# A change to a kernel

A Trainium2 kernel in Tile. Each change is traced through the code before it is run; then its result is given, and at the end why.

## The inputs

From the reference program:

~~~python
D_MODEL = 1024
BATCH = 1
SEQ = 1024
DEPTH = 1
CHUNK = 64
EPS = 1e-6
GLA_HEADS = 4
GLA_DK = 128
GLA_DV = 128
GLA_LOWRANK = 16
GLA_TAU = 16.0
GLA_QK = GLA_HEADS * GLA_DK
GLA_V = GLA_HEADS * GLA_DV
SGU_GROUPS = 4
SGU_GROUP_DIM = 128
SGU_BLOCK = 128
SGU_W = SGU_GROUPS * SGU_GROUP_DIM
PEER_HEADS = 8
PEER_DKEY = 256
PEER_NKEYS = 128
PEER_TOPK = 16
PEER_EXPERTS = PEER_NKEYS * PEER_NKEYS
PEER_TOKEN_BLOCK = 128
IN_COLS = (GLA_QK, GLA_QK, GLA_V, GLA_V, GLA_LOWRANK, SGU_W, SGU_W, D_MODEL, D_MODEL)
IN_WIDTH = sum(IN_COLS)
kernel_name = "hybrid_gla_sgu_peer_block"
_drawn_inputs = setup_inputs
def setup_inputs(seed: int = 0) -> dict:
    key = jax.random.key(seed)
    ks = jax.random.split(key, 24)
    f32 = jnp.float32
    L, D = DEPTH, D_MODEL
    nrm = lambda k, shape, scale: jax.random.normal(k, shape, f32) * scale
    return {
        "x": jax.random.normal(ks[0], (BATCH, SEQ, D), f32),
        "norm1_g": 1.0 + nrm(ks[1], (L, D), 0.02),
        "w_in": nrm(ks[2], (L, D, IN_WIDTH), D ** -0.5),
        "w_gate_up": nrm(ks[3], (L, GLA_LOWRANK, GLA_QK), GLA_LOWRANK ** -0.5),
        "b_gate": 1.0 + nrm(ks[4], (L, GLA_QK), 0.1),
        "gla_norm_g": 1.0 + nrm(ks[5], (L, GLA_V), 0.02),
        "sgu_ln_g": 1.0 + nrm(ks[6], (L, SGU_W), 0.02),
        "sgu_ln_b": nrm(ks[7], (L, SGU_W), 0.02),
        "sgu_w": nrm(ks[8], (L, SGU_GROUPS, SGU_BLOCK, SGU_BLOCK), 0.5 * SGU_BLOCK ** -0.5),
        "sgu_b": 1.0 + nrm(ks[9], (L, SGU_GROUPS, SGU_BLOCK), 0.02),
        "w_branch_a": nrm(ks[10], (L, GLA_V, D), GLA_V ** -0.5),
        "w_branch_b": nrm(ks[11], (L, SGU_W, D), SGU_W ** -0.5),
        "w_out": nrm(ks[12], (L, D, D), D ** -0.5),
        "norm2_g": 1.0 + nrm(ks[13], (L, D), 0.02),
        "peer_wq": nrm(ks[14], (L, D, PEER_HEADS * PEER_DKEY), D ** -0.5),
        "peer_k1": nrm(ks[15], (L, PEER_NKEYS, PEER_DKEY // 2), (PEER_DKEY // 2) ** -0.5),
        "peer_k2": nrm(ks[16], (L, PEER_NKEYS, PEER_DKEY // 2), (PEER_DKEY // 2) ** -0.5),
        "peer_u": nrm(ks[17], (L, PEER_EXPERTS, D), D ** -0.5),
        "peer_v": nrm(ks[18], (L, PEER_EXPERTS, D), PEER_HEADS ** -0.5),
        "final_g": 1.0 + nrm(ks[19], (D,), 0.02),
    }
def setup_inputs(seed=0):
    import zlib
    import numpy as np
    out = dict(_drawn_inputs(seed))
    spreads = {}
    factors = {'gla_norm_g': 64.664,
     'sgu_ln_g': 140.776,
     'sgu_ln_b': 138.804,
     'sgu_b': 65.345,
     'final_g': 22.737,
     'norm2_g': 20.09}
    for name, (base, spread) in spreads.items():
        noise = np.random.default_rng([zlib.crc32(name.encode()), seed]).standard_normal(out[name].shape)
        drawn = base * np.exp(spread * noise) if base else spread * noise
        out[name] = __import__('jax').numpy.asarray(drawn.astype(out[name].dtype))
    for name, factor in factors.items():
        out[name] = (out[name] * factor).astype(out[name].dtype)
    return out
~~~

## The kernel

This version passes the check below. Parts that the changes do not touch are left out, as marked.

~~~python
from contextlib import ExitStack
import concourse.bass as bass
import concourse.tile as tile
from concourse import mybir
from concourse.masks import make_identity
from concourse._compat import with_exitstack
F32 = mybir.dt.float32
F32R = mybir.dt.float32r
BF16 = mybir.dt.bfloat16
I32 = mybir.dt.int32
U32 = mybir.dt.uint32
AF = mybir.ActivationFunctionType
ALU = mybir.AluOpType
AX = mybir.AxisListType
SYNC = mybir.DependencyInfo(mybir.DependencyClass.Sync, mybir.DependencyReason.DATA)
NOSYNC = mybir.DependencyInfo(mybir.DependencyClass.NoSync, mybir.DependencyReason.DATA)
PSUM = bass.MemoryType.PSUM
DRAM = bass.MemoryType.DRAM
P = 128
T = 1024
D = 1024
DC = D // P
NBLK = T // P
EPS = 1e-6
HEADS = 8
TOPK = 16
HK = HEADS * TOPK
NEG = -3.0e38
GROUPS = ("gg", "ggd", "ddd")
HEAD = 72
GI = 4
GT = 32
G2 = 4
GVB = 6
RAWB = {"h": 3, "u": 2, "v": 2}
GUB = 5
GUX = 4
WZB = 2
ARB = 2
UAHEAD = (4, 2)
VAHEAD = 2
ROWV = (1, 3)
WRB = 2
TGB = 5
GAHEAD = 2
RATE_TOPK = 0.55
RATE_TOPK2 = 1.4
RATE_U = (0.35, 0.7, 0.65)
RATE_V = (0.2, 0.4, 0.3)
RATE_R = (0.25, 0.65)
RATE_G = 1.0
SCRATCH = 4096
RECTS = ((0, 1, 16), (1, 3, 8), (4, 4, 4), (8, 8, 1))
NCAND = sum(na * nb for _, na, nb in RECTS)
CH_SV, CH_K, CH_V, CH_R, CH_SU, CH_Q, CH_GA, CH_GB = 0, 4, 8, 12, 16, 20, 24, 32
@with_exitstack
def block_kernel(ctx: ExitStack, tc: tile.TileContext, a, out):
    nc = tc.nc
    kinds = "".join(GROUPS)
    DB = [b for b in range(NBLK) if kinds[b] == "d"]
    GB = [b for b in range(NBLK) if kinds[b] == "g"]
    ROWS = [GB[n] for n in ROWV]
    NB = len(DB)
    TB = NB * P
    const = ctx.enter_context(tc.tile_pool(name="const", bufs=1))
    keep = ctx.enter_context(tc.tile_pool(name="keep", bufs=1))
    dram = ctx.enter_context(tc.tile_pool(name="dram", bufs=1, space=DRAM))
    pmm = ctx.enter_context(tc.tile_pool(name="pmm", bufs=4, space=PSUM))
    gat = ctx.enter_context(tc.tile_pool(name="gat", bufs=1))
    fx0 = ctx.enter_context(ExitStack())
    pools = {"sm": fx0.enter_context(tc.tile_pool(name="psm", bufs=4, space=PSUM))}
    fr = fx0.enter_context(tc.tile_pool(name="fr", bufs=1))
    tkx = ctx.enter_context(ExitStack())
    kd = tkx.enter_context(tc.tile_pool(name="kd", bufs=1, side="right"))
    pools["gux"] = tkx.enter_context(tc.tile_pool(name="gux", bufs=1, side="right"))
    tk = tkx.enter_context(tc.tile_pool(name="tk", bufs=1, side="right"))
    ident = const.tile([P, P], F32, name="ident")
    make_identity(nc, ident)
    iota_f = const.tile([P, TOPK], BF16, name="iota_f")
    nc.gpsimd.iota(iota_f, pattern=[[1, TOPK]], base=0, channel_multiplier=0,
                   allow_small_or_imprecise_dtypes=True)
    h_d = [dram.tile([P, D], F32, name=f"h_d{b}") for b in range(NBLK)]
    n2_d = [dram.tile([P, D], F32, name=f"n2_d{b}") for b in range(NBLK)]
    s_d = [dram.tile([P, 2 * HEADS, P], F32, name=f"s_d{b}") for b in range(NBLK)]
    idx_f, ij, gate = {}, {}, {}
    for b in range(NBLK):
        if b in DB:
            ij[b] = kd.tile([P, 2, HK], F32, name=f"ij{b}")
        else:
            idx_f[b] = keep.tile([P, HK], F32, name=f"idx_f{b}")
        gate[b] = (kd if b in DB else keep).tile([P, HK], F32, name=f"gate{b}")
    g_d = {b: dram.tile([P // GT, P, P, GT], F32, name=f"g_d{b}") for b in DB}
    iota_r = const.tile([P, P], BF16, name="iota_r")
    nc.gpsimd.iota(iota_r, pattern=[[1, P]], base=0, channel_multiplier=0, allow_small_or_imprecise_dtypes=True)
    state0 = fr.tile([P, 4, P], F32, name="state", tag="state", bufs=2)
    nc.vector.memset(state0, 0.0)
    S = {"state": state0, "group": 0}
    last = {}
    def paced(ins):
        if "pe" in last:
            tc.add_manual_dep(ins.ins, last["pe"].name, SYNC, reason="pace")
        return ins.ins
    def queued(ins, engine):
        if engine in last:
            tc.add_manual_dep(ins.ins, last[engine].name, NOSYNC, reason="pace")
    def mm_ps(name):
        t = pmm.tile([P, 512], F32, name=name, tag="mm")
        return t
    def sm_ps(name):
        t = pools["sm"].tile([P, 512], F32, name=name, tag="sm")
        return t
    def rstd_of(pool, v, n, name):
        r = pool.tile([P, n], F32, name=name + "r", tag="nr", bufs=4)
        nc.vector.tensor_scalar(r.bitcast(I32), v.bitcast(I32), -0.5, float(0x5f3759df), op0=ALU.mult, op1=ALU.add)
        h = pool.tile([P, n], F32, name=name + "h", tag="nh", bufs=2)
        nc.vector.tensor_scalar(h, v, -0.5, None, op0=ALU.mult)
        q = pool.tile([P, n], F32, name=name + "q", tag="nq", bufs=2)
# ... lines 118 to 125 left out
    def var_tile(pool, n, name):
        return pool.tile([P, n], F32, name=name + "v", tag="nv", bufs=2)
    def square_half(pool, ss, x, half, junk):
        nc.scalar.activation(junk, x[:, half * 512:(half + 1) * 512], AF.Square, scale=D ** -0.5,
                             accum_out=ss[:, half:half + 1])
    def ss_tile(pool, name):
        return pool.tile([P, 2], F32, name=name + "ss", tag=name + "ss", bufs=4)
    def rstd_rows(pool, ss, name):
        v = var_tile(pool, 1, name)
        nc.vector.tensor_scalar(v, ss[:, 0:1], ss[:, 1:2], EPS, op0=ALU.add, op1=ALU.add)
        return rstd_of(pool, v, 1, name)
    def scale_rows(o, x, r, g):
        for half in range(2):
            hs = slice(half * 512, (half + 1) * 512)
            nc.vector.scalar_tensor_tensor(o[:, hs], x[:, hs], r, g[:, hs], op0=ALU.mult, op1=ALU.mult)
    def transpose_split(src, hi, lo, nch):
        for c0 in range(0, nch, 4):
            ps = sm_ps("tp")
            for c in range(4):
                nc.tensor.transpose(ps[:, c * P:(c + 1) * P], src[:, (c0 + c) * P:(c0 + c + 1) * P], ident)
            pv = ps.rearrange("p (c t) -> p c t", c=4)
            nc.scalar.activation(hi[:, c0:c0 + 4, :], pv, AF.Copy)
            nc.vector.tensor_tensor(lo[:, c0:c0 + 4, :], pv, hi[:, c0:c0 + 4, :].bitcast(F32), op=ALU.subtract)
    kT = const.tile([P, 2, P], F32, name="kT")
    wgb = fr.tile([17, 512], F32, name="wgb")
    wga = wgb
    mask = fr.tile([P, P], F32, name="mask")
# ... lines 153 to 156 left out
    ind = fr.tile([P, 2], F32, name="ind")
# ... lines 158 to 160 left out
    def bcast_row(pool, src, n, name, tag=None, bufs=1):
        t = pool.tile([P, n], F32, name=name, tag=tag or name, bufs=bufs)
        nc.sync.dma_start(t, src.to_broadcast([P, n]))
        return t
    wal = fr.tile([P, DC, 16], F32, name="wal")
    wsp = fr.tile([P, 4, P], F32, name="wsp")
    lnT = fr.tile([P, 2, 4], F32, name="lnT")
    sgb = fr.tile([P, 512], F32, name="sgb")
    gout = fr.tile([P, 512], F32, name="gout")
    def load_constants():
# ... lines 171 to 177 left out
        ones = fr.tile([P, P], F32, name="ones")
# ... lines 179 to 187 left out
    def front_all(groups, pump, after_group):
        TGM = max(len(g) for g in groups) * P
        fx = ExitStack()
        fp = fx.enter_context(tc.tile_pool(name="fp", bufs=1))
        wp = fx.enter_context(tc.tile_pool(name="wp", bufs=2))
        wk = fx.enter_context(tc.tile_pool(name="wk", bufs=2))
        def load_w(src, c0, n):
            hi = wp.tile([P, DC, n * P], F32R, name="whi", tag="whi")
            lo = wp.tile([P, DC, n * P], F32R, name="wlo", tag="wlo")
            for j in range(n):
                raw = wp.tile([P, DC, P], F32, name="wraw", tag="wraw", bufs=WRB)
                nc.sync.dma_start(raw, src[c0 + j])
                sl = slice(j * P, (j + 1) * P)
                nc.scalar.activation(hi[:, :, sl], raw, AF.Copy)
                eng = nc.gpsimd if S["group"] else nc.vector
                eng.tensor_tensor(lo[:, :, sl], raw, hi[:, :, sl].bitcast(F32), op=ALU.subtract)
            return hi, lo
        def mm3(ps, lh, ll, rh, rl, n, stop=True):
            for c in range(n):
                nc.tensor.matmul(ps, lh(c), rh(c), start=c == 0, stop=False)
                nc.tensor.matmul(ps, lh(c), rl(c), start=False, stop=False)
                mm = nc.tensor.matmul(ps, ll(c), rh(c), start=False, stop=stop and c == n - 1)
            last["pe"] = mm.ins
            pump(n * 3 * ps.shape[-1] / 2400.0)
        def pair(name, tag, n, TG):
            hi = fp.tile([P, n, TGM], F32R, name=name + "h", tag=tag + "h")
            lo = fp.tile([P, n, TGM], F32R, name=name + "l", tag=tag + "l")
            return hi[:, :, :TG], lo[:, :, :TG]
# ... lines 216 to 230 left out
        def proj_tr(G, src, c0, n, evac, m):
            mh, ml = m
            TG = G["TG"]
            for c2 in range(0, n, 2):
                hi, lo = load_w(src, c0 + c2, 2)
                for j in range(2):
                    sl = slice(j * P, (j + 1) * P)
                    ps = mm_ps("pt")
                    mm3(ps[:, :TG], lambda c: hi[:, c, sl], lambda c: lo[:, c, sl],
                        lambda c: mh[:, c, :], lambda c: ml[:, c, :], DC)
                    evac(c2 + j, ps[:, :TG])
        def per_block(G, name, tag):
            pairs = [fp.tile([P, 2, 512], F32, name=name, tag=f"{tag}{b}") for b in range(0, G["nb"], 2)]
            return [pairs[b // 2][:, b % 2, :] for b in range(G["nb"])]
        def sq():
            t = wk.tile([P, 512], BF16, name="sq", tag="sq", bufs=1)
            return t
        def norm1_load(G):
            G["kv"] = []
            xq = fp.tile([P, 1, D], F32, name="xq", tag="q")
            for b in range(G["nb"]):
                x = xq[:, b, :] if b < 1 else fp.tile([P, D], F32, name="xs", tag=f"s{2 * b - 2}")
                t0 = (G["g0"] + b) * P
                nc.sync.dma_start(x, a["x"][t0:t0 + P, :])
                G["kv"].append(x)
                if b == 0:
                    G["g1"] = bcast_row(fp, a["g1"], D, "g1", "grow")
        def norm1_rows(G, b):
            x = G["kv"][b]
            ss = ss_tile(wk, "r1")
            for half in range(2):
                square_half(wk, ss, x, half, sq())
            scale_rows(x, x, rstd_rows(wk, ss, "r1"), G["g1"])
        def norm1_tr(G):
            G["n1"] = pair("n1", "nA", DC, G["TG"])
            for b in range(G["nb"]):
                bl = slice(b * P, (b + 1) * P)
                transpose_split(G["kv"][b], G["n1"][0][:, :, bl], G["n1"][1][:, :, bl], DC)
        def sv_proj(G):
            G["sv"] = per_block(G, "sv", "s")
            proj_nat(G, a["wt"], CH_SV, lambda b, sl, ps: nc.scalar.activation(
                G["sv"][b][:, sl], ps, AF.Gelu_apprx_tanh), G["n1"])
        def sgu_block(G, b):
            sv, su, (ybh, ybl) = G["sv"][b], G["su"], G["yb"]
            st = wk.tile([P, 6], F32, name="st", tag="st")
            nc.vector.bn_stats(st, sv)
            mv = wk.tile([P, 2], F32, name="mv", tag="mv")
# ... lines 278 to 295 left out
        def decay_block(G, b):
            bl = slice(b * P, (b + 1) * P)
            zp = sm_ps("zp")
            nc.tensor.matmul(zp, G["alr"][:, bl], wga, start=True, stop=True)
            la = G["scr"][:, b, :]
            z = G["scr"][:, G["nb"] + b, :]
            nc.scalar.activation(z, zp, AF.Copy)
            nc.vector.scalar_tensor_tensor(la, z, -1.0, z, op0=ALU.mult, op1=ALU.min)
            return z, la
        def decay_ln(zl, la):
            nc.scalar.activation(la, la, AF.Exp)
            nc.scalar.activation(la, la, AF.Ln, bias=1.0)
            for z, l in zl:
                nc.vector.scalar_tensor_tensor(l, z, 0.0, l, op0=ALU.min, op1=ALU.subtract)
        def decay_rest(G, b, la):
            sp = sm_ps("sp")
            nc.tensor.matmul(sp, mask, la, start=True, stop=True)
            nc.scalar.activation(G["kd"][b], sp, AF.Exp, scale=1.0 / 16.0)
            tp = sm_ps("tot")
            for h in range(4):
                nc.tensor.matmul(tp[:, h * 2:h * 2 + 2], la[:, h * P:(h + 1) * P], ind, start=True, stop=True)
            dec = fp.tile([P, 8], F32, name="dec", tag=f"dec{b}")
            nc.scalar.activation(dec, tp[:, 0:8], AF.Exp, scale=1.0 / 16.0)
            G["dec"].append(dec)
        def state_block(G, b):
            kd, vv, dec = G["kd"][b], G["vv"][b], G["dec"][b]
            op = sm_ps("op")
            for ch in range(2):
# ... lines 324 to 328 left out
                new = fr.tile([P, 4, P], F32, name="state", tag="state", bufs=2)
# ... lines 330 to 338 left out
            ss = wk.tile([P, 4], F32, name="oss", tag="oss")
# ... lines 340 to 349 left out
        def branches(G):
            TG, nb, n1 = G["TG"], G["nb"], G["n1"]
            su = fp.tile([P, 4, TGM], F32, name="su", tag="q")
# ... lines 353 to 355 left out
            alr = fp.tile([17, TGM], F32, name="alr")
            nc.vector.memset(alr, 1.0)
            wah = wp.tile([P, DC, P], F32R, name="wah", tag="whi")
            wall = wp.tile([P, DC, P], F32R, name="wall", tag="wlo")
# ... lines 360 to 368 left out
            kvt = fp.tile([P, nb, D], F32, name="kv", tag="nBh")
            kv = [kvt[:, b, :] for b in range(nb)]
            G["scr"] = fp.tile([P, 2 * nb, 512], F32, name="scr", tag="nBl")
# ... lines 372 to 383 left out
            qT = fp.tile([P, 4, TGM], F32, name="qT", tag="q")
# ... lines 385 to 390 left out
            def r_evac(b, sl, ps):
                th = G["scr"][:, b, sl]
                nc.scalar.activation(th, ps, AF.Tanh, scale=0.5)
                rs = G["rs"][b][:, sl]
                nc.vector.scalar_tensor_tensor(rs, th, 1.0, ps, op0=ALU.add, op1=ALU.mult)
                nc.vector.tensor_tensor(rs, rs, gout[:, sl], op=ALU.mult)
# ... lines 397 to 402 left out
        def merge(G, nxt):
# ... lines 404 to 408 left out
            for c2 in range(0, DC, 2):
                tgs = {}
                for br, base in ((0, CH_GA), (1, CH_GB)):
                    def g_evac(j, ps):
                        tg = wk.tile([P, TGM], F32, name="tg", tag="tg", bufs=TGB)
                        nc.scalar.activation(tg[:, :TG], ps, AF.Tanh, scale=0.5)
                        tgs[br, j] = tg[:, :TG]
# ... lines 416 to 435 left out
            ht = [fp.tile([P, D], F32, name="ht", tag=("yah", "yal", "ybh", "ybl")[b]) for b in range(nb)]
# ... lines 437 to 442 left out
            def n2_tr(b):
                bl = slice(b * P, (b + 1) * P)
                transpose_split(ht[b], G["n2"][0][:, :, bl], G["n2"][1][:, :, bl], DC)
            for q2 in range(2):
                def o_evac(b, sl, ps):
                    hs = ht[b][:, q2 * 512 + sl.start:q2 * 512 + sl.stop]
                    nc.vector.scalar_tensor_tensor(hs, ps, 0.5, hs, op0=ALU.mult, op1=ALU.add)
                    if sl.start:
                        square_half(wk, ss[b], ht[b], q2, sq())
                    if q2 and sl.start:
                        nc.sync.dma_start(h_d[G["g0"] + b], ht[b])
                        scale_rows(ht[b], ht[b], rstd_rows(wk, ss[b], "r2"), g2)
                        nc.sync.dma_start(n2_d[G["g0"] + b], ht[b])
                        if not nxt and b:
                            n2_tr(b - 1)
# ... lines 458 to 463 left out
        def queries(G):
            TG, nb = G["TG"], G["nb"]
            late = []
            def scores():
                c, qp = late.pop(0)
                G["heads"] = (c + 1) // 2
                sps = sm_ps("sps")
                for b in range(nb):
                    nc.tensor.matmul(sps[:, b * P:(b + 1) * P], qp[:, b * P:(b + 1) * P], kT[:, c % 2, :],
                                     start=True, stop=True)
                sc = wk.tile([P, TGM], F32, name="sc", tag="tg", bufs=TGB)
                nc.scalar.activation(sc[:, :TG], sps[:, :TG], AF.Copy)
                for b in range(nb):
                    nc.sync.dma_start(s_d[G["g0"] + b][:, c, :], sc[:, b * P:(b + 1) * P])
            def q_evac(c, ps):
                qp = wk.tile([P, TGM], F32, name="qp", tag="tg", bufs=TGB)
                nc.scalar.activation(qp[:, :TG], ps, AF.Copy)
                if late:
                    scores()
                late.append((c, qp))
            proj_tr(G, a["wq"], 0, 2 * HEADS, q_evac, G["n2"])
            scores()
        Gs, g0 = [], 0
# ... lines 487 to 503 left out
    def top16(v, ix, s):
        n = s.shape[-1]
        nc.vector.max(v[:, 0:8], s)
        nc.vector.max_index(ix[:, 0:8], v[:, 0:8], s)
        s2 = tk.tile([P, P], F32, name="s2")
        nc.vector.match_replace(out=s2[:, :n], in_to_replace=v[:, 0:8], in_values=s, imm_value=NEG)
        nc.vector.max(v[:, 8:16], s2[:, :n])
        nc.vector.max_index(ix[:, 8:16], v[:, 8:16], s2[:, :n])
    def topk_steps(b, G):
        vals = tk.tile([P, HK], F32, name="vals")
        pos = tk.tile([P, HK], U32, name="pos")
        ix = tk.tile([P, 2, HK], U32, name="ix")
        xi = tk.tile([P, 2, HK], BF16, name="xi")
        ab = tk.tile([P, 2, HK], BF16, name="ab")
        yz = ij[b] if b in DB else tk.tile([P, 2, HK], F32, name="yz")
        sm = tk.tile([P, HEADS], F32, name="sm")
        rc = tk.tile([P, HEADS], F32, name="rc")
        v = tk.tile([P, HEADS, 2, TOPK], F32, name="v")
        cd = tk.tile([P, HEADS, NCAND], F32, name="cd")
        for h in range(HEADS):
# ... lines 524 to 526 left out
            s = tk.tile([P, 2, P], F32, name="s")
# ... lines 528 to 561 left out
        for h0 in range(0, HEADS, nh):
            hk = slice(h0 * TOPK, (h0 + nh) * TOPK)
            for half in range(2):
                eq = tk.tile([P, TOPK, nh * TOPK], BF16, name="eq", tag="cd")
                sh = [P, TOPK, nh * TOPK]
                nc.vector.tensor_tensor(eq, ab[:, half, hk].unsqueeze(1).to_broadcast(sh),
                                        iota_f.unsqueeze(2).to_broadcast(sh), op=ALU.is_equal)
                e4 = eq.rearrange("p j (h k) -> p j h k", h=nh)
                nc.vector.tensor_tensor(e4, e4, xi[:, half, hk].rearrange("p (h j) -> p j h", h=nh).unsqueeze(3)
                                        .to_broadcast([P, TOPK, nh, TOPK]), op=ALU.mult)
                nc.vector.tensor_reduce(yz[:, half, hk], eq.rearrange("p j k -> p k j"), axis=AX.X, op=ALU.add)
                yield 3.2
        if b in GB:
            nc.vector.scalar_tensor_tensor(idx_f[b], y, float(P), z, op0=ALU.mult, op1=ALU.add)
        g = gate[b].rearrange("p (h k) -> p h k", h=HEADS)
        vb = vals.rearrange("p (h k) -> p h k", h=HEADS)
        nc.vector.tensor_tensor(g, vb, vb[:, :, 0:1].to_broadcast([P, HEADS, TOPK]), op=ALU.subtract)
        nc.scalar.activation(gate[b], gate[b], AF.Exp)
        nc.vector.tensor_reduce(sm, g, axis=AX.X, op=ALU.add)
        nc.vector.reciprocal(rc, sm)
        nc.vector.tensor_tensor(g, g, rc.unsqueeze(2).to_broadcast([P, HEADS, TOPK]), op=ALU.mult)
        decoded.add(b)
        yield 1.5
    def gate_steps(gb, b):
        while b not in decoded:
            yield WAIT
        tp = sm_ps("gtp")
        for n, src in enumerate((ij[b][:, 0, :], ij[b][:, 1, :], gate[b])):
            queued(nc.tensor.transpose(tp[:, n * P:(n + 1) * P], src, ident), "pe")
        T = gb.tile([P, 3, P], F32, name="gT")
        queued(nc.scalar.activation(T[:, 0:3, :].rearrange("p n t -> p (n t)"), tp[:, 0:3 * P], AF.Copy), "act")
        yield 1.0
        st, late = [None], []
        def product():
            q, J, W = late.pop(0)
            ps = sm_ps("gp")
            for x in range(4):
                queued(nc.tensor.matmul(ps[:, x * P:(x + 1) * P], J[:, x, :], W[:, x, :], start=True, stop=True), "pe")
            t0 = 4 * q % GT
            if t0 == 0:
                st[0] = gb.tile([P, P, GT], F32, name="gst", bufs=3)
            queued(nc.scalar.activation(st[0][:, :, t0:t0 + 4], ps.rearrange("p (t i) -> p i t", t=4), AF.Copy), "act")
            if t0 + 4 == GT:
                nc.sync.dma_start(g_d[b][4 * q // GT], st[0])
        for q in range(P // 4):
            J = gb.tile([P, 4, P], F32, name="gJ", bufs=GAHEAD + 1)
            W = gb.tile([P, 4, P], F32, name="gW", bufs=GAHEAD + 1)
            qs = slice(4 * q, 4 * q + 4)
            queued(nc.vector.tensor_tensor(J, T[:, 1, qs].unsqueeze(2).to_broadcast([P, 4, P]),
                                           iota_r.unsqueeze(1).to_broadcast([P, 4, P]), op=ALU.is_equal), "dve")
            queued(nc.vector.tensor_tensor(W, T[:, 0, qs].unsqueeze(2).to_broadcast([P, 4, P]),
                                           iota_r.unsqueeze(1).to_broadcast([P, 4, P]), op=ALU.is_equal), "dve")
            for x in range(4):
                t = 4 * q + x
                queued(nc.scalar.activation(W[:, x, :], W[:, x, :], AF.Copy, scale=T[:, 2, t:t + 1]), "act")
            late.append((q, J, W))
            if len(late) > GAHEAD:
                product()
            yield 2.3
        while late:
            product()
        yield 0
    def finish(pool, b, x, fg, junk):
        ss = ss_tile(pool, "rf")
        for half in range(2):
            square_half(pool, ss, x, half, junk[:, half * 512:(half + 1) * 512])
        scale_rows(x, x, rstd_rows(pool, ss, "rf"), fg)
        nc.sync.dma_start(out[b * P:(b + 1) * P, :], x)
    ws, iTs, iis, wz, hvs, turn = {}, {}, {}, [], {}, [0]
    def start_v(gv):
        pools["gatv"] = gv
        for r in range(WZB):
            wz.append(gv.tile([P, 4, 64], F32, name=f"wz{r}"))
            nc.gpsimd.memset(wz[r], 0.0)
    def gv_tile():
        return pools["gatv"].tile([P, D], F32, name="gv", bufs=GVB)
    def gu_tile():
        turn[0] += 1
        if "gux" in pools and turn[0] % (GUB + GUX) < GUX:
            return pools["gux"].tile([P, D], F32, name="gux", bufs=GUX)
        return gat.tile([P, D], F32, name="gu", bufs=GUB)
    def final_g():
        return bcast_row(pools["gatv"], a["gf"], D, "fg", "gv", GVB)
    def gather_steps():
        def u_steps(b):
            while b not in decoded:
                yield WAIT
            ii = gat.tile([P, HK], I32, name="ii", bufs=2)
            nc.vector.tensor_copy(ii, idx_f[b])
            n2 = gat.tile([P, D], F32, name="gn2")
            nc.sync.dma_start(n2, n2_d[b])
            hv = hvs[b] = gat.tile([P, HK], F32, name="hv", bufs=4)
            us = []
            def dot():
                u, k = us.pop(0)
                queued(nc.vector.scalar_tensor_tensor(u, u, 1.0, n2, op0=ALU.mult, op1=ALU.mult,
                                                      accum_out=hv[:, k:k + 1]), "dve")
            def flush():
                while us:
                    dot()
            S["flush"] = flush
            iis[b] = ii
            for k in range(HK):
                u = gu_tile()
                paced(nc.gpsimd.indirect_dma_start(out=u, out_offset=None, in_=a["pu"],
                                                   in_offset=bass.IndirectOffsetOnAxis(ap=ii[:, k:k + 1], axis=0)))
                us.append((u, k))
                if len(us) > UAHEAD["gux" not in pools]:
                    dot()
                yield 1.4
            while us:
                dot()
            ws[b] = None
            yield 0
        def weights_of(b):
            gv = pools["gatv"]
            w = gv.tile([P, HK], F32, name="w", bufs=2)
            nc.scalar.activation(w, hvs[b], AF.Gelu_apprx_tanh)
            nc.vector.tensor_tensor(w, w, gate[b], op=ALU.mult)
            ws[b] = w
            if b in ROWS:
                return
            tp = mm_ps("wtp")
            queued(nc.tensor.transpose(tp[:, 0:P], idx_f[b], ident), "pe")
            iTs[b] = gv.tile([P, P], I32, name="iT", bufs=2)
            queued(nc.scalar.activation(iTs[b], tp[:, 0:P], AF.Copy), "act")
            tp = mm_ps("wtp")
            queued(nc.tensor.transpose(tp[:, 0:P], w, ident), "pe")
            wT = gv.tile([P, 32, 4], F32, name="wT", bufs=2)
            queued(nc.scalar.activation(wT.rearrange("p t g -> p g t"),
                                        tp[:, 0:P].rearrange("p (g t) -> p g t", g=4), AF.Copy), "act")
            ws[b] = wT
        def v_rows(b):
            weights_of(b)
            w = ws[b]
            res = gat.tile([P, D], F32, name="rh", tag="gu", bufs=GUB)
            nc.sync.dma_start(res, h_d[b])
            acc = pools["pr"].tile([P, 2, 512], F32, name="racc").rearrange("p a d -> p (a d)")
            vs, src = [], [res]
            def add():
                v, k = vs.pop(0)
                o = res_out() if k == HK - 1 else acc
                queued(nc.vector.scalar_tensor_tensor(o, v, w[:, k:k + 1], src[0], op0=ALU.mult, op1=ALU.add), "dve")
                src[0] = o
            def res_out():
                return gat.tile([P, D], F32, name="rres", tag="gu", bufs=GUB)
            for k in range(HK):
                v = gv_tile() if k % 2 else gat.tile([P, D], F32, name="gr", tag="gu", bufs=GUB)
                paced(nc.gpsimd.indirect_dma_start(out=v, out_offset=None, in_=a["pv"],
                                                   in_offset=bass.IndirectOffsetOnAxis(ap=iis[b][:, k:k + 1], axis=0)))
                vs.append((v, k))
                if len(vs) > (VAHEAD if q_v.its or q_u.its else 2 * VAHEAD):
                    add()
                yield 1.4
            while vs:
                add()
            finish(gat, b, src[0], final_g(), acc)
            yield 0
        def v_steps(b):
            acc = pools["gv"].tile([P, 2, 512], F32, name="gacc")
            def weights(r):
                z = wz[r % WZB]
                queued(nc.scalar.activation(z[:, :, 31:32], ws[b][:, r, :].unsqueeze(2), AF.Copy), "act")
            def products(r, g0, vs):
                z = wz[r % WZB]
                for dh in range(2):
                    for x, v in enumerate(vs):
                        g = g0 + x
                        queued(nc.tensor.matmul(acc[32 * g:32 * g + 32, dh, :], z[:, g, 31 - r:63 - r],
                                                v[:, dh * 512:(dh + 1) * 512], start=r == 0, stop=r == 31,
                                                tile_position=(0, 32 * g)), "pe")
            weights_of(b)
            prev = None
            for n in range(64):
                r, g0 = n // 2, n % 2 * 2
                if g0 == 0:
                    weights(r)
                vs = []
                for g in (g0, g0 + 1):
                    v = gv_tile()
                    t = 32 * g + r
                    paced(nc.gpsimd.indirect_dma_start(out=v, out_offset=None, in_=a["pv"],
                                                       in_offset=bass.IndirectOffsetOnAxis(ap=iTs[b][:, t:t + 1], axis=0)))
                    vs.append(v)
                    yield 1.4
                if prev is not None:
                    products(*prev)
                prev = r, g0, vs
            products(*prev)
            yield 0
            res = gat.tile([P, D], F32, name="gres", tag="gu", bufs=GUB)
            nc.sync.dma_start(res, h_d[b])
            flat = acc.rearrange("p a d -> p (a d)")
            nc.vector.tensor_tensor(res, res, flat, op=ALU.add)
            finish(gat, b, res, final_g(), flat)
            yield 0
        def all_u():
            for b in GB:
                yield from u_steps(b)
            q_r.rate = RATE_R[1]
        def all_r():
            for b in ROWS:
                while b not in ws or "pr" not in pools:
                    yield WAIT
                yield from v_rows(b)
        def all_v():
            for b in GB:
                if b not in ROWS:
                    while b not in ws or "gatv" not in pools:
                        yield WAIT
                    yield from v_steps(b)
        return all_u(), all_v(), all_r()
    queues = []
    WAIT = object()
    class Queue:
        def __init__(self, rate, turns=False):
            self.its, self.rate, self.credit, self.turns = [], rate, 0.0, turns
            queues.append(self)
        def run(self, us):
            self.credit = min(self.credit, 0.0) + us * self.rate if not self.its else self.credit + us * self.rate
            waits = 0
            while self.its and self.credit > 0 and waits < len(self.its):
                c = next(self.its[0], None)
                if c is None:
                    self.its.pop(0)
                    continue
                if c is WAIT:
                    waits += 1
                else:
                    waits = 0
                    self.credit -= c
                if self.turns:
                    self.its.append(self.its.pop(0))
            if waits:
                self.credit = min(self.credit, 0.0)
    def pump(us):
        for q in queues:
            q.run(us)
    def drain():
        while any(q.its for q in queues):
            pump(10.0)
    def dense(pump):
        TP = TB // 2 if TB > 512 else TB
        NP = TB // TP
        with tc.tile_pool(name="dn", bufs=1) as dn, ExitStack() as dvx:
            nh = dn.tile([P, DC, TB], F32R, name="dnh")
            nl = dn.tile([P, DC, TB], F32R, name="dnl")
            raws = {}
            def split(pool, dst, src):
                n = 2 if dst == "u" else GI
                hi = pool.tile([P, D], F32R, name=dst + "h", tag=dst + "h", bufs=n)
                lo = pool.tile([P, D], F32R, name=dst + "l", tag=dst + "l", bufs=n)
                raw = raws[dst].tile([P, D], F32, name="raw" + dst, bufs=RAWB["h" if raws["u"] is not raws.get("v") else dst])
                nc.sync.dma_start(raw, src)
                nc.scalar.activation(hi, raw, AF.Copy)
                last["dve"] = nc.vector.tensor_tensor(lo, raw, hi.bitcast(F32), op=ALU.subtract).ins
                return hi, lo
            a_d = [dram.tile([P, TB], F32, name=f"a_d{i}") for i in range(HEAD)]
            def h_phase(i):
                uh, ul = split(dn, "u", a["ut"][i])
                A = dn.tile([P, TB], F32, name="A", bufs=2)
                for p in range(NP):
                    ts_ = slice(p * TP, (p + 1) * TP)
                    ps = mm_ps("hp")
                    for c in range(DC):
                        cs = slice(c * P, (c + 1) * P)
                        nc.tensor.matmul(ps[:, :TP], uh[:, cs], nh[:, c, ts_], start=c == 0, stop=False)
                        nc.tensor.matmul(ps[:, :TP], uh[:, cs], nl[:, c, ts_], start=False, stop=False)
                        mm = nc.tensor.matmul(ps[:, :TP], ul[:, cs], nh[:, c, ts_], start=False, stop=c == DC - 1)
                    last["pe"] = mm.ins
                    last["act"] = nc.scalar.activation(A[:, ts_], ps[:, :TP], AF.Gelu_apprx_tanh).ins
                    pump(DC * 3 * (TP / 2400.0 + 0.012))
                return A
            with tc.tile_pool(name="gb", bufs=1) as gb:
                raws["u"] = gb
                q_g = Queue(RATE_G)
                q_g.its.extend(gate_steps(gb, b) for b in DB)
                for bb in range(NB):
                    n2 = gb.tile([P, D], F32, name="dn2", tag="gst", bufs=3)
                    nc.sync.dma_start(n2, n2_d[DB[bb]])
                    bl = slice(bb * P, (bb + 1) * P)
                    transpose_split(n2, nh[:, :, bl], nl[:, :, bl], DC)
                for i in range(HEAD):
                    nc.sync.dma_start(a_d[i], h_phase(i))
                while q_g.its or q_topk.its:
                    q_topk.run(5.0)
                    q_g.run(5.0)
            del pools["gux"]
            S["flush"]()
            tkx.close()
            fx1.close()
            pools["pr"] = px.enter_context(tc.tile_pool(name="pr", bufs=1, space=PSUM))
            q_u.rate, q_v.rate = RATE_U[2], RATE_V[2]
            dv = raws["u"] = raws["v"] = dvx.enter_context(tc.tile_pool(name="dv", bufs=1))
            acc = [dv.tile([P, D], F32, name=f"dacc{b}") for b in range(NB)]
            for b in range(NB):
                nc.sync.dma_start(acc[b], h_d[DB[b]])
            held = {}
            def gates(i):
                at = i // G2
                if held.get("at") != at:
                    G = dv.tile([P, NB, P // GT, G2, GT], F32, name="G", bufs=2)
                    for s in range(NB):
                        nc.sync.dma_start(G[:, s].rearrange("p q i t -> p q (i t)"),
                                          g_d[DB[s]][:, :, at * G2:(at + 1) * G2, :].rearrange("q j i t -> j q (i t)"))
                    held["at"], held["G"] = at, G
                return held["G"][:, :, :, i % G2, :]
            def gated(i, A):
                G = gates(i)
                ah = dv.tile([P, TB], F32R, name="ah", bufs=GI + 1)
                al = dv.tile([P, TB], F32R, name="al", bufs=GI + 1)
                v = A.rearrange("p (s q t) -> p s q t", s=NB, q=P // GT)
                nc.vector.tensor_tensor(v, v, G, op=ALU.mult)
                last["act"] = nc.scalar.activation(ah, A, AF.Copy).ins
                last["dve"] = nc.vector.tensor_tensor(al, A, ah.bitcast(F32), op=ALU.subtract).ins
                return ah, al
            def v_phase(group, done=lambda b: None):
                for b in range(NB):
                    bl = slice(b * P, (b + 1) * P)
                    for dh in range(2):
                        ds_ = slice(dh * 512, (dh + 1) * 512)
                        ps = mm_ps("vp")
                        n = len(group)
                        for x, (ah, al, vh, vl) in enumerate(group):
                            nc.tensor.matmul(ps, ah[:, bl], vh[:, ds_], start=x == 0, stop=False)
                            nc.tensor.matmul(ps, ah[:, bl], vl[:, ds_], start=False, stop=False)
                            mm = nc.tensor.matmul(ps, al[:, bl], vh[:, ds_], start=False, stop=x == n - 1)
                        last["pe"] = mm.ins
                        pump(n * 3 * (512 / 2400.0 + 0.014))
                        last["dve"] = nc.vector.tensor_tensor(acc[b][:, ds_], acc[b][:, ds_], ps, op=ALU.add).ins
                    done(b)
            pairs = sorted(range(P // G2), key=lambda n: (n + 0.5) / HEAD if n * G2 < HEAD
                           else (n - HEAD // G2 + 0.5) / (P - HEAD))
            order = [n * G2 + x for n in pairs for x in range(G2)]
            prev, cur = None, []
            for n, i in enumerate(order):
                if i < HEAD:
                    A = dv.tile([P, TB], F32, name="Ar", bufs=ARB)
                    nc.sync.dma_start(A, a_d[i])
                else:
                    A = h_phase(i)
                ah, al = gated(i, A)
                if not cur and prev is not None:
                    v_phase(prev)
                vh, vl = split(dv, "v", a["pv"][i * P:(i + 1) * P, :])
                cur.append((ah, al, vh, vl))
                if len(cur) == GI or n == P - 1:
                    prev, cur = cur, []
            fg = bcast_row(dn, a["gf"], D, "fg", "uh", 2)
            v_phase(prev, lambda b: finish(dn, DB[b], acc[b], fg,
                                           dv.tile([P, D], F32, name="fj", tag="rawu", bufs=RAWB["u"])))
    q_topk, q_u, q_v, q_r = Queue(RATE_TOPK), Queue(RATE_U[0]), Queue(RATE_V[0]), Queue(RATE_R[0])
    decoded = set()
    def after_group(G):
        q_topk.its.extend(topk_steps(b, G) for b in range(G["g0"], G["g0"] + G["nb"]))
    for q, it in zip((q_u, q_v, q_r), gather_steps()):
        q.its.append(it)
    fx = front_all(GROUPS, pump, after_group)
    fx.close()
    fx0.close()
    q_topk.rate, q_u.rate, q_v.rate = RATE_TOPK2, RATE_U[1], RATE_V[1]
    with tc.tile_pool(name="pgv", bufs=1, space=PSUM) as pgv, ExitStack() as px:
        pools["gv"] = pgv
        fx1 = px.enter_context(ExitStack())
        pools["sm"] = fx1.enter_context(tc.tile_pool(name="psm2", bufs=2, space=PSUM))
        start_v(ctx.enter_context(tc.tile_pool(name="gatv", bufs=1)))
# ... lines 928 to 930 left out
def layouts(i):
    import numpy as np
    def c(x):
        return np.ascontiguousarray(x)
    def chunks(w):
        n = w.shape[1] // P
        return c(w.reshape(DC, P, n, P).transpose(2, 1, 0, 3))
    r = {k: np.asarray(v) for k, v in i.items()}
    w = r["w_in"][0]
    q, k, v, rr, al, su, sv, ga, gb = np.split(w, np.cumsum([512, 512, 512, 512, 16, 512, 512, 1024])[:8], axis=1)
    wt = chunks(np.concatenate([sv, k, v, rr, su, q, ga, gb], axis=1))
    wab = np.concatenate([r["w_branch_a"][0], r["w_branch_b"][0]], axis=0)
    u = r["peer_u"][0]
    return {
        "x": c(r["x"][0]),
        "wt": wt,
        "walr": c(al.reshape(DC, P, 16).transpose(1, 0, 2)),
        "w_ga": c(np.concatenate([r["w_gate_up"][0], r["b_gate"]], axis=0)),
        "wab": chunks(wab),
        "wo": chunks(r["w_out"][0]),
        "wq": chunks(r["peer_wq"][0]),
        "kT": c(np.stack([r["peer_k1"][0].T, r["peer_k2"][0].T], axis=1)),
        "g1": c(r["norm1_g"]),
        "g2": c(r["norm2_g"]),
        "gf": c(r["final_g"][None]),
        "lnT": c(np.stack([r["sgu_ln_g"], r["sgu_ln_b"]]).reshape(2, 4, P).transpose(2, 0, 1)),
        "gla_g": c(r["gla_norm_g"]),
# ... lines 958 to 963 left out
def kernel(**inputs):
# ... lines 965 to 968 left out
    for name, x in layouts(inputs).items():
        arrays["in_" + name] = x
        args[name] = nc.dram_tensor("in_" + name, x.shape, mybir.dt.from_np(x.dtype), kind="ExternalInput").ap()
    y = nc.dram_tensor("out_y", (T, D), F32, kind="ExternalOutput").ap()
# ... lines 973 to 977 left out
~~~

## The check

Each version is built for the chip and then run in the instruction-level simulator with its race detector on. The run must end, and the outputs must be finite and agree with the reference within bounds. A version can fail by a data race, a semaphore race, a deadlock, NaN or inf, wrong values, a read of memory that it has not written, or a refusal by the build. The simulator fills memory that was never written with NaN and refuses most reads of bytes that still belong to an earlier tile. Tile gives a tile its slot at its first write; tiles of one tag take their slots in the order in which the code first writes them, while other ready work may be reordered; a deadlock over slots is found when the kernel is built.

## Change 1, to the kernel above

~~~diff
--- before.py
+++ after.py
@@ -26,28 +26,27 @@
 TOPK = 16
 HK = HEADS * TOPK
 NEG = -3.0e38
-GROUPS = ("gg", "ggd", "ddd")
+GROUPS = ("gg", "gdd", "ddd")
 HEAD = 72
 GI = 4
 GT = 32
 G2 = 4
-GVB = 6
-RAWB = {"h": 3, "u": 2, "v": 2}
+GVB = 4
+RAWB = 3
 GUB = 5
 GUX = 4
 WZB = 2
-ARB = 2
 UAHEAD = (4, 2)
 VAHEAD = 2
-ROWV = (1, 3)
+ROWV = (0, 1, 2)
 WRB = 2
 TGB = 5
 GAHEAD = 2
 RATE_TOPK = 0.55
 RATE_TOPK2 = 1.4
-RATE_U = (0.35, 0.7, 0.65)
-RATE_V = (0.2, 0.4, 0.3)
-RATE_R = (0.25, 0.65)
+RATE_U = (0.35, 0.7, 0.4)
+RATE_V = (0.2, 0.4, 0.4)
+RATE_R = (0.4, 0.6)
 RATE_G = 1.0
 SCRATCH = 4096
 RECTS = ((0, 1, 16), (1, 3, 8), (4, 4, 4), (8, 8, 1))
@@ -599,7 +598,7 @@
                 queued(nc.tensor.matmul(ps[:, x * P:(x + 1) * P], J[:, x, :], W[:, x, :], start=True, stop=True), "pe")
             t0 = 4 * q % GT
             if t0 == 0:
-                st[0] = gb.tile([P, P, GT], F32, name="gst", bufs=3)
+                st[0] = gb.tile([P, P, GT], F32, name="gst", bufs=2)
             queued(nc.scalar.activation(st[0][:, :, t0:t0 + 4], ps.rearrange("p (t i) -> p i t", t=4), AF.Copy), "act")
             if t0 + 4 == GT:
                 nc.sync.dma_start(g_d[b][4 * q // GT], st[0])
@@ -811,7 +810,7 @@
                 n = 2 if dst == "u" else GI
                 hi = pool.tile([P, D], F32R, name=dst + "h", tag=dst + "h", bufs=n)
                 lo = pool.tile([P, D], F32R, name=dst + "l", tag=dst + "l", bufs=n)
-                raw = raws[dst].tile([P, D], F32, name="raw" + dst, bufs=RAWB["h" if raws["u"] is not raws.get("v") else dst])
+                raw = raws[dst].tile([P, D], F32, name="raw" + dst, tag="raw", bufs=RAWB)
                 nc.sync.dma_start(raw, src)
                 nc.scalar.activation(hi, raw, AF.Copy)
                 last["dve"] = nc.vector.tensor_tensor(lo, raw, hi.bitcast(F32), op=ALU.subtract).ins
@@ -819,7 +818,7 @@
             a_d = [dram.tile([P, TB], F32, name=f"a_d{i}") for i in range(HEAD)]
             def h_phase(i):
                 uh, ul = split(dn, "u", a["ut"][i])
-                A = dn.tile([P, TB], F32, name="A", bufs=2)
+                A = dn.tile([P, TB], F32, name="A", bufs=3)
                 for p in range(NP):
                     ts_ = slice(p * TP, (p + 1) * TP)
                     ps = mm_ps("hp")
@@ -837,7 +836,7 @@
                 q_g = Queue(RATE_G)
                 q_g.its.extend(gate_steps(gb, b) for b in DB)
                 for bb in range(NB):
-                    n2 = gb.tile([P, D], F32, name="dn2", tag="gst", bufs=3)
+                    n2 = gb.tile([P, D], F32, name="dn2", tag="gst", bufs=2)
                     nc.sync.dma_start(n2, n2_d[DB[bb]])
                     bl = slice(bb * P, (bb + 1) * P)
                     transpose_split(n2, nh[:, :, bl], nl[:, :, bl], DC)
@@ -896,7 +895,7 @@
             prev, cur = None, []
             for n, i in enumerate(order):
                 if i < HEAD:
-                    A = dv.tile([P, TB], F32, name="Ar", bufs=ARB)
+                    A = dn.tile([P, TB], F32, name="Ar", tag="A", bufs=3)
                     nc.sync.dma_start(A, a_d[i])
                 else:
                     A = h_phase(i)
@@ -909,7 +908,7 @@
                     prev, cur = cur, []
             fg = bcast_row(dn, a["gf"], D, "fg", "uh", 2)
             v_phase(prev, lambda b: finish(dn, DB[b], acc[b], fg,
-                                           dv.tile([P, D], F32, name="fj", tag="rawu", bufs=RAWB["u"])))
+                                           dv.tile([P, D], F32, name="fj", tag="raw", bufs=RAWB)))
     q_topk, q_u, q_v, q_r = Queue(RATE_TOPK), Queue(RATE_U[0]), Queue(RATE_V[0]), Queue(RATE_R[0])
     decoded = set()
     def after_group(G):
~~~

### Trace

1. The hunks, in order.
 - GROUPS: "ggd" becomes "gdd". GVB goes from 6 to 4 and RAWB from a dict to 3. ARB is gone. ROWV becomes (0, 1, 2). The third RATE_U, RATE_V and both RATE_R entries change.
 - `gst` and its sharer `dn2`: bufs 3 to 2.
 - `raw`: one tag "raw", bufs 3, in gb and later in dv. `fj` uses that tag.
 - `A`: bufs 2 to 3 in dn. `Ar` moves from dv to dn under tag "A".

2. Shapes. kinds = "gggddddd", so GB = [0, 1, 2], DB = [3..7], NB = 5, TB = 640. TP = 320 and NP = 2. A matmul output of 320 fp32 takes 1280 of a bank's 2048 bytes, so it stays in one bank. `A.rearrange("p (s q t) -> p s q t", s=NB, q=P // GT)` gives 5*4*32 = 640, and G is [P, 5, 4, 4, 32], which `G[..., i % G2, :]` slices to match. `ij`, `gate` and `g_d` are built from DB, so block 3 gets its own. These shapes agree.

3. Does `gst` with two slots stall? `dn2` for bb = 0..4 is written by DMA and read by `transpose_split`; each is released by those reads. In `product`, a `gst` is filled by eight copies and then stored before the next is first written. At most one is unfinished, so two slots are enough.

4. The shared "raw" tag. In `split`, the DMA, the activation and the subtract are emitted together, so each tile's last reader precedes the next `raw` in code. `raws["v"]` is set with `raws["u"]` to dv before any "v" split. `fj` is written by the Square activations and has no later reader. Three slots close this.

5. The shared "A" tag. For i < HEAD, `nc.sync.dma_start(A, a_d[i])` is the first write; `gated` multiplies A in place and reads it twice before the next A is taken. For i >= HEAD, `h_phase` writes both halves first. In the head loop the store `a_d[i]` is the last reader. No A is carried beyond its trip; `cur` carries ah, al, vh and vl. ah/al have GI + 1 = 5 slots: `v_phase(prev)` comes after one new `gated`, making 4 + 1 live.

6. GVB = 4 in `v_rows`. Odd k takes `gv`, even k takes `gu`. With 2 * VAHEAD = 4 pending, at most three are odd. `fg` follows `while vs: add()`, so no gather is still pending. For `gu`, the worst case beside u is res + gr + three u = 5 with GUB = 5; with q_u ended it is res + three gr. That count closes.

7. ROWV = (0, 1, 2): ROWS = [0, 1, 2]. `all_v` finds no block outside ROWS, so its generator ends at once and `v_steps` never runs; `gacc` and `wT` are unused. `weights_of` returns before the transposes, so `iTs` is never made, and `v_rows` uses `iis[b][:, k:k + 1]` instead. This lengthens the life of `ii`. The declaration is `ii = gat.tile([P, HK], I32, name="ii", bufs=2)`. Can three `ii` tiles pass through two slots?

8. Before the change, rows were blocks 1 and 3. ii0 had its last read in `u_steps(0)`, ii1 was kept for `v_rows(1)`, ii2 ended in `u_steps(2)`, and ii3 took its slot. Two slots were just enough. Now ii0 and ii1 are both kept for the row phase, and ii2 needs a third place unless all 128 gathers of `v_rows(0)` come first.

9. When is ii2 first written in code? `all_u` runs blocks in sequence, each costing 128 * 1.4 = 179.2 credits, so `u_steps(2)` starts once 358.4 are spent. `all_r` waits on `"pr" not in pools`, and "pr" is set only after the 72 head phases. Each `h_phase` pumps 2 * 24 * (320/2400 + 0.012) = 6.98 us, so 72 give about 502 us; at RATE_U[1] = 0.7 that is about 352 credits. The front adds to this: about 72 chunk columns at 8*3*1024/2400 = 10.24 us make some 737 us in all, by an estimate from the weight widths since parts of the front are left out. Whatever follows the decoding of block 0 counts at 0.35. The total exceeds 358 before "pr" exists unless the front adds almost nothing.

10. If u were slower, would the order reverse? In the row phase q_u and q_r both run at 0.4 (RATE_U[2], RATE_R[0]). `v_rows(0)` needs 179.2 credits, and `u_steps(1)` would need that many left over for `u_steps(2)` to come after it. The 352 credits of the heads alone rule that out unless decoding blocked u for about half that phase. q_topk starts in the front and runs at 1.4 in the heads. `topk_steps` is partly left out, so its exact cost is not seen, but such a delay is far from the likely figures.

11. So in code order, `nc.vector.tensor_copy(ii, idx_f[b])` for b = 2 comes while ii0 still has readers to come. Slots: ii0 in 0, ii1 in 1. ii2 waits for the release of ii0, which depends on `v_rows(0)`'s last gather.

12. Can the scheduler move `v_rows(0)` ahead? Its res and even-k tiles have `tag="gu", bufs=GUB` in gat, the tag of the tiles in gat that `u_steps(2)` gathers into. Tiles of one tag are first written in code order. The `gu` tiles of `u_steps(2)` need `ii2` as gather offsets, so they cannot be written before ii2. The later `gr` tiles of `v_rows(0)` cannot pass them. The ring is: ii2 waits for ii0's release; that waits for the gathers of `v_rows(0)`; those wait behind the `gu` gathers of block 2; those wait for ii2. No line breaks it.

13. Remaining places. `hv` has four slots for three blocks. `racc` is two banks, one slot; each `v_rows` ends its use in `finish` before the next begins in code. PSUM: pmm 4 + pgv unused + pr 2, within eight banks. The SBUF total cannot be formed from the printed lines: nh/nl, acc, G and ah/al grow, while gst, gv, raw and Ar shrink.

14. Weighing: the slot ring over `ii` holds on any schedule in which block 2's u phase is emitted before block 0's row phase ends, which the pacing figures make nearly certain. A refusal for space is possible but unsupported. The forecast is a deadlock over slots, found when the kernel is built.

Verdict before the run: it deadlocks (chance of passing: 6 in 100).

### Result

The version was refused by the build.

~~~text
ValueError: Not enough space for pool "dv" with 109 kb per partition, max_allocated=0 in MemoryType.SB. There was 104.6875 kb per partition left
  Pool allocated at kernel.py:854
  line 973, in kernel: block_kernel(tc, args, y)
~~~

## Trying a fix

Pool "dv" asks for 109 kb. With NB = 5 and TB = 640, kb per partition: `dacc` 20, `G` 20, `ah`/`al` 25, `vh`/`vl` 32, `raw` 12, total 109; 104.6875 remain. The GROUPS line set it off, enlarging `dacc`, `G` and `ah`/`al`. A repair must supply 4.3125 kb. RAWB = 2 gives 4, and each raw's readers precede the next raw. WZB = 1 gives 1 more in `gatv`: with ROWV = (0, 1, 2), `v_steps` never uses `wz`. Thus 105 meets 105.6875, keeping blocks, rows and sharing. The same ROWV line leaves step 12's ring: `ii` gets three slots. `hv`, written for only three blocks, gives one back, so `gat` stays equal.

~~~diff
--- before.py
+++ after.py
@@ -33,8 +33,8 @@
 G2 = 4
 GVB = 4
-RAWB = 3
+RAWB = 2
 GUB = 5
 GUX = 4
-WZB = 2
+WZB = 1
 UAHEAD = (4, 2)
 VAHEAD = 2
@@ -646,9 +646,9 @@
             while b not in decoded:
                 yield WAIT
-            ii = gat.tile([P, HK], I32, name="ii", bufs=2)
+            ii = gat.tile([P, HK], I32, name="ii", bufs=3)
             nc.vector.tensor_copy(ii, idx_f[b])
             n2 = gat.tile([P, D], F32, name="gn2")
             nc.sync.dma_start(n2, n2_d[b])
-            hv = hvs[b] = gat.tile([P, HK], F32, name="hv", bufs=4)
+            hv = hvs[b] = gat.tile([P, HK], F32, name="hv", bufs=3)
             us = []
             def dot():
~~~

`dv` needs 105 kb against 105.6875, and the `ii`/`hv` exchange of 512 bytes each leaves `gat` level. Three `ii` slots hold all row blocks, so block 2 no longer waits for the rows of block 0. Two shared `raw` slots bring no ring, as no raw outlives its split. The margin is 0.6875 kb. An unseen ring over `gu`, or the PSUM pool `pgv` that now holds no tile, remains the risk; a pass is likely. Chance of passing: 82 in 100.

The patched version passed the check.

The pass confirms that the space now suffices; the patched version was not run on a chip. The patch cures the fault. It gives up the third `raw` slot, part of the change; the second `wz` tile had no user beyond its memset. One slot for `G` would free 10 kb instead; that version was not built. No run tested the `ii` and `hv` hunks alone, so neither is proven.

## Why change 1 failed

Pools open at the same time share one partition's space, and a pool that exceeds what is left is refused by the build. The kernel before the change was protected by NB = 4: its `dv` took 104 kb and about 1.19 stayed free. The pools around it grew by a net 0.5: `dn` by 11.5, less 10 in `gatv` and 1 in `keep`. `dv` grew by 5.

On a chip. The build refuses this version, so no program exists and nothing reaches a chip.

The trace in hindsight. Step 13 went wrong: "The SBUF total cannot be formed from the printed lines". The old and new sums can be compared without the small norm tiles and the scratch. It listed what grows and what shrinks without numbers. Every `dv` tile is printed, and so are the large tiles of `const`, `keep`, `gat`, `gatv` and `dn`: about 1.8 + 3 + 27 + 19 + 63.5 = 114.3. With `dv` that is 223.3 KiB before the small norm tiles, against the 224 KiB per partition that the Trainium skill's SBUF page gives before any DMA scratch. `SCRATCH = 4096` hints at 4 KiB of such scratch, though its use is in left-out lines. The same sum for the kernel before the change is 217.8. Step 14 then called a refusal for space "unsupported".

The slot ring over `ii` in steps 7 to 12 was never met: the refusal came first, and the patched version has three slots for three blocks. Whether the ring would have closed with two remains likely but unproved.

To carry over. When a change alters tile shapes, slot counts or which tiles a pool holds, add up the bytes of every pool open at the same time, as old total against new, before tracing slots. Growth of 5.5 KiB mattered here because the passing kernel was nearly full.
